# A change to a kernel

A Trainium2 kernel in raw Bass. Each change is traced through the code before it is run; then its result is given, and at the end why.

## The inputs

From the reference program:

~~~python
D_MODEL = 1024
BATCH = 1
SEQ = 256
DEPTH = 2
D_CONV = D_MODEL // 2
D_POOL = D_MODEL // 2
CONV_K = 31
POOL_WINDOWS = (2, 4, 8, 16)
N_POOL_GROUPS = len(POOL_WINDOWS)
POOL_GROUP = D_POOL // N_POOL_GROUPS
POOL_OUT_GROUP = D_MODEL // N_POOL_GROUPS
N_BRANCHES = 2
D_IN = 2 * D_CONV + D_POOL + N_BRANCHES * D_MODEL
N_EXPERT_GROUPS = 4
EXPERTS_PER_GROUP = 8
N_EXPERTS = N_EXPERT_GROUPS * EXPERTS_PER_GROUP
TOP_K = 2
D_EXPERT = D_MODEL // 4
N_MOD = 6
EPS = 1e-6
HEAD_DIM = 64
DIFF_HEADS = 4
DIFF_VDIM = 2 * HEAD_DIM
SB_HEADS = 8
DIFF_WIDTH = DIFF_HEADS * DIFF_VDIM
SB_WIDTH = SB_HEADS * HEAD_DIM
MIX_WIDTH = DIFF_WIDTH + SB_WIDTH
DIFF_QK = DIFF_HEADS * 2 * HEAD_DIM
SB_QK = SB_HEADS * HEAD_DIM
IN_WIDTH = 2 * DIFF_QK + DIFF_WIDTH + 2 * SB_QK + SB_WIDTH
Q_BLOCK = 128
PEER_HEADS = 8
N_KEYS = 128
N_EXPERTS_2 = N_KEYS * N_KEYS
PEER_TOPK = 16
HALF_Q = 128
QUERY_DIM = 2 * HALF_Q
TOKEN_CHUNK = 128
DEEPNORM_ALPHA = (2.0 * DEPTH) ** 0.25
LN_EPS = 1e-5
def setup_inputs(seed=0):
    out = dict(first_inputs(seed))
    for name, value in second_inputs(seed + 1).items():
        if name != "x":
            out[name + "_2"] = value
    return out
def setup_inputs(seed=0):
    import zlib
    import numpy as np
    out = dict(_drawn_inputs(seed))
    spreads = {}
    factors = {'conv_b': 3.312,
     'conv_ln_g': 2.701,
     'conv_ln_b': 4.582,
     'b_conv_out': 3.813,
     'b_router_group': 4.485,
     'b_router_expert': 4.693,
     'subln_g_2': 5.442}
    for name, (base, spread) in spreads.items():
        noise = np.random.default_rng([zlib.crc32(name.encode()), seed]).standard_normal(out[name].shape)
        drawn = base * np.exp(spread * noise) if base else spread * noise
        out[name] = __import__('jax').numpy.asarray(drawn.astype(out[name].dtype))
    for name, factor in factors.items():
        out[name] = (out[name] * factor).astype(out[name].dtype)
    return out
~~~

## The kernel

This version passes the check below. Parts that the changes do not touch are left out, as marked.

~~~python
import math
from contextlib import ExitStack
import concourse.bass as bass
import numpy as np
from concourse import mybir
F32 = mybir.dt.float32
BF16 = mybir.dt.bfloat16
F32R = mybir.dt.float32r
U32 = mybir.dt.uint32
I32 = mybir.dt.int32
ALU = mybir.AluOpType
ACT = mybir.ActivationFunctionType
AX = mybir.AxisListType
P = 128
D = 1024
T = 256
L = 2
KC = D // P
TH = T // P
CK = 31
DCONV = 512
CC = DCONV // P
# ... lines 23 to 25 left out
TOP = 2
# ... lines 27 to 29 left out
PH, PTOP, NK = 8, 16, 128
# ... lines 31 to 34 left out
SLOTS = 3
# ... lines 36 to 44 left out
IN2_T, WO_T, WQ_T, KEY_T, U_T = 12, 4, 8, 1, NK // 2
# ... lines 46 to 48 left out
J_KEY = J_WQ + WQ_T
J_U = J_KEY + KEY_T
J_V = J_U + U_T
TILES2 = J_V + U_T
TILES = L * (TILES1 + TILES2)
LIN2_T = IN2_T + WO_T + WQ_T
PAIRS2 = LIN2_T + 2 * U_T
# ... lines 56 to 67 left out
AT_TOKEN, AT_WEIGHT, AT_EXPERT, AT_N = 0, 1, 2, 32
assert len(MOE_ORDER) == 3 * STEPS and len(MOE_ORDER) % MOE_SLOTS == 0 and (2 * T - 1) // CAP == OVER
ADA_N = 512
ADA_COLS = 4 * ADA_N // P
ADA_GROUPS = 3
ADA_SLOTS = 4
ADA_STEP = 2
assert ADA_GROUPS * 4 * ADA_N == 6 * D
# ... lines 76 to 81 stand in the diff
UN_WO, UN_WQ, UN_SC, UN_U = 12, 16, 24, 32
UNITS2 = UN_U + U_T
BASE2 = L * UNITS1
PARTS1, PARTS2 = 6, 7
assert UNITS1 % LB == 0 and UNITS2 % LB == 0
def columns(parts):
    at, out = 0, {}
    for name, n in parts:
        out[name] = (at, at + n)
        at += n
    return out, at
COL1, NCOL1 = columns([("norm_g", KC), ("b_ada", 6 * KC), ("conv_w", CC * CK), ("conv_b", CC),
                       ("ln_g", CC), ("ln_b", CC), ("b_out", KC), ("pool_scale", KC), ("ffn_g", KC),
                       ("router_w", KC * NR), ("router_b", NR)])
COL2, NCOL2 = columns([("subln_g", 1), ("keep", 1), ("lambda_init", 1), ("ln1_g", KC), ("ln1_b", KC),
                       ("ln2_g", KC), ("ln2_b", KC), ("lam_q", 2 * HD), ("lam_k", 2 * HD)])
COLC, NCOLC = columns([("final_g", KC), ("c", KC)])
def program(nc, w_ada, wstream, w_moe, x_in, params1, params2, consts, inv_count, out):
    ctx = ExitStack()
    with ctx:
        def sb(name, shape, dt=F32):
            return ctx.enter_context(nc.sbuf_tensor(name, shape, dt))
        def sem(name):
            return ctx.enter_context(nc.semaphore(name))
        slot = [sb(f"slot{i}", [P, TILE]) for i in range(SLOTS)]
        w_hi = [sb(f"w_hi{i}", [P, HALF], F32R) for i in range(2)]
        w_lo = [sb(f"w_lo{i}", [P, HALF], F32R) for i in range(2)]
        arena = sb("arena", [P, NK, T])
        xT = sb("xT", [P, KC, T])
        iota = sb("iota", [P, 2 * T])
        ident = sb("ident", [P, P])
# ... lines 113 to 140 stand in the diff
        act_lo = [x_parts[:, 1, b, :] for b in range(2)]
        def par(t, cols, name):
            a, b = cols[name]
            return t[:, a:b]
        def area(at, n):
            return arena[:, at:at + n, :]
        def flat(at, n):
            return arena[:, at:at + n, :].rearrange("p a b -> p (a b)")
        FIRST_ADA = [flat(at, 8) for at in (24, 32, 40, 48, 64, 72, 80, 88)]
# ... lines 150 to 157 left out
        VPAD = flat(64, 5)[:, 0:CC * (T + CK - 1)].rearrange("p (c t) -> p c t", c=CC)
        UP, CV = area(69, 4), area(73, 4)
        PPAD = [flat(77 + 5 * i, 5)[:, 0:CC * (T + 16)].rearrange("p (c t) -> p c t", c=CC) for i in range(4)]
# ... lines 161 to 166 left out
        XAW = [flat(14, 1)[0:AT_N, b * P:(b + 1) * P] for b in range(2)]
# ... lines 168 to 170 left out
        PICK = flat(16, 8).rearrange("p (q h s) -> p q h s", q=TOP, h=TH)
        XS = flat(24, 18).rearrange("p (k s) -> p k s", k=KC)
        XW = [flat(42 + 4 * b, 4).rearrange("p (k s) -> p k s", k=KC) for b in range(2)]
        XA = flat(50, 3)[0:AT_N, 0:WINDOWS]
# ... lines 175 to 193 left out
        LAM_PRODUCTS = arena[:, 127, 0:2 * HD]
# ... lines 195 to 197 left out
        LN_STD, LN_SCALE, LN_SHIFT = (flat(8, 1)[:, 40 + 8 * i:42 + 8 * i] for i in range(3))
        ALPHA_I = iota[:, 3 * P:4 * P]
# ... lines 200 to 218 left out
        acc = ctx.enter_context(nc.psum_tensor("acc", [P, 4, 512], F32))
        duo = ctx.enter_context(nc.psum_tensor("duo", [P, 2, 512], F32))
        lin = [ctx.enter_context(nc.psum_tensor(f"lin{i}", [P, 512], F32))[:, :] for i in range(LB - 1)]
        lin.append(duo[:, 0, :])
        stat = duo[:, 1, :]
        accT = acc[:, :, :].rearrange("p b (c t) -> p (b c) t", c=2)
        ADA_SUM, ADA_TURNED = acc[:, 3, :], acc[:, 2, :]
        GATE_UP, TURNED = lin[0], lin[1]
        sb_bank = (lin[2], stat)
# ... lines 228 to 249 left out
        lin_free = sem("lin_free")
# ... lines 251 to 274 left out
        sc_done, smax_ready, e_ready = sem("sc_done"), sem("smax_ready"), sem("e_ready")
        att_ready, tr_done, tr_out = sem("att_ready"), sem("tr_done"), sem("tr_out")
        dpv_done, dpv_out, dsq_ready, dss_done = sem("dpv_done"), sem("dpv_out"), sem("dsq_ready"), sem("dss_done")
        dvar_ready, dstd_ready = sem("dvar_ready"), sem("dstd_ready")
        z_done, na_ready, l1_ready, lf_ready = sem("z_done"), sem("na_ready"), sem("l1_ready"), sem("lf_ready")
        lat_done, wl_ready, we_ready, ww_ready = sem("lat_done"), sem("wl_ready"), sem("we_ready"), sem("ww_ready")
        spv_done, spv_out = sem("spv_done"), sem("spv_out")
# ... lines 282 to 289 stand in the diff
        final_ready, stored = sem("final_ready"), sem("stored")
        def turned_bank(j):
            return lin[j][:, :] if j < LB else acc[:, 0, :]
        def ada_range(l):
            return (0 if l == 0 else ADA_GROUPS * l * KC), min(ADA_GROUPS * (l + 1), ADA_GROUPS * L - 1) * KC
        def ada_groups_of(l):
            first, last = ada_range(l)
# ... lines 297 to 299 left out
        def _(sp):
# ... lines 301 to 312 left out
            def stream(first, n):
                with sp.Fori(0, n) as i:
# ... lines 315 to 317 left out
            def expert_tile(l, i, at):
                s = i % MOE_SLOTS
                sp.wait_ge(moe_free[s], l * MOE_ROUNDS + i // MOE_SLOTS + 1)
                sp.dma_start(moe_slot[s], w_moe[at]).then_inc(moe_loaded[s], 16)
            for l in range(L):
# ... lines 323 to 329 left out
                for j in range(SLOTS, TILES1):
                    block1_tile(l, j)
                    at = first + ADA_SLOTS + ADA_STEP * (j - SLOTS)
                    for n in range(at, min(at + ADA_STEP, last)):
# ... lines 334 to 337 left out
                sp.sem_inc(ring_open, 1)
                first_over = MOE_AT[NE, 0]
                for i, (step, q) in enumerate(MOE_ORDER):
                    if i == first_over:
                        sp.wait_ge(over_ready, l + 1)
                        sp.sem_inc(ring_open, 1)
# ... lines 344 to 351 left out
        def _(pool):
            pool.dma_start(xT[:, :, :], x_in[:, :, :]).then_inc(x_loaded, 16)
            pool.dma_start(par1[:, 0:NCOL1], params1[0]).then_inc(par1_loaded, 16)
            pool.dma_start(invc[:, :, :], inv_count[:, :, :]).then_inc(inv_loaded, 16)
# ... lines 356 to 374 left out
            for l in range(L):
                pool.wait_ge(layer_end1, l + 1)
                if l >= 1:
                    pool.dma_start(par1[:, 0:NCOL1], params1[l]).then_inc(par1_loaded, 16)
# ... lines 379 to 383 left out
            with pool.Fori(0, L) as l:
                pool.wait_ge(layer_end2, l + 1)
                pool.dma_start(par2[:, 0:NCOL2], params2[l]).then_inc(par2_loaded, 16)
                for b in range(TH):
                    for h in range(DH):
                        nc.gpsimd.iota(ALIBI[:, h, b, :], [[-1, T]], base=b * P, channel_multiplier=1,
# ... lines 390 to 407 left out
        def _(pe):
            mm = nc.tensor.matmul
# ... lines 410 to 412 left out
            def column_sum(value, src, n):
                for k in range(n):
                    if k % (n // 2) == 0:
                        pe.wait_ge(stat_in, value * 2 - 1 + k // (n // 2))
                    last = mm(stat[:, 0:T], ones[:, :], src[:, k, :], start=(k == 0), stop=(k == n - 1))
                last.then_inc(stat_out, 1)
            def linear(count, j, rhs, unit, base_unit):
                w = loaded(count, j)
                pe.wait_ge(lin_free, base_unit + unit + 1)
                bank = lin[unit % LB]
                wv = w[:, :].rearrange("p (k n) -> p k n", k=KC)
                for n in range(2):
                    for k in range(KC):
                        last = mm(bank[:, n * T:(n + 1) * T], wv[:, k, n * P:(n + 1) * P], rhs[:, k, :],
                                  start=(k == 0), stop=(k == KC - 1))
                last.then_inc(slot_free[j % SLOTS], 1)
            for s in range(SLOTS):
                pe.sem_inc(slot_free[s], 1)
            for s in range(MOE_SLOTS):
                pe.sem_inc(moe_free[s], 1)
            pe.sem_inc(half_done, 2)
# ... lines 434 to 440 stand in the diff
            zero_row = zeros[:, 0:1].to_broadcast([P, 512])
            def open_acc():
                for b in range(4):
                    mm(acc[:, b, :], zeros[:, :], zero_row, start=True, stop=False)
            def close_acc(done):
                for b in range(4):
                    last = mm(acc[:, b, :], zeros[:, :], zero_row, start=False, stop=True)
                last.then_inc(done, 1)
            def half_tile(rings, c, j0, pairs, outs, closed, x_low=None, x_first=False):
                pe.wait_ge(hi_ready, pairs * 2 + c + 1)
                hi, lo = w_hi[c % 2], w_lo[c % 2]
                def add(out_, w, x, start, stop):
                    a, b = (x, w) if x_first else (w, x)
                    return mm(out_, a, b, start=start, stop=stop)
                for out_, terms in outs:
                    for i, (cols_, x) in enumerate(terms):
                        add(out_, hi[:, cols_], x[0], start=(closed and i == 0), stop=False)
                if x_low is not None:
                    pe.wait_ge(act_lo_ready, x_low)
                for out_, terms in outs:
                    for cols_, x in terms:
                        last = add(out_, hi[:, cols_], x[1], start=False, stop=False)
                last.then_inc(hi_used, 1)
                if c % 2 == 0:
                    pe.wait_ge(split_ready, pairs + c // 2 + 2)
                else:
                    j = j0 + c // 2
                    pe.wait_ge(slot_free[j % SLOTS], rings + j // SLOTS + 2)
                for out_, terms in outs:
                    for i, (cols_, x) in enumerate(terms):
                        last = add(out_, lo[:, cols_], x[0], start=False, stop=(closed and i == len(terms) - 1))
                last.then_inc(half_done, 1)
            def gather_bank(k):
                return acc[:, k % 7, :] if k % 7 < 4 else lin[k % 7 - 4]
            def whole_x(k):
                return slice(k * P, (k + 1) * P), (x_hi[:, k, :], x_lo[:, k, :])
            def ada_part(group, k, tile, closed):
                if k == 0:
                    pe.wait_ge(ada_rows, group)
                for g in range(4):
                    last = mm(ADA_SUM[32 * g:32 * g + 32, :], c_wide[:, k, :], tile[:, g * ADA_N:(g + 1) * ADA_N],
# ... lines 482 to 490 left out
            def ada_tiles(first, last):
                for n in range(first, last):
# ... lines 493 to 495 left out
                    if k == KC - 1:
                        mm(ADA_SUM[:, :], zeros[:, :], zero_row, start=False, stop=True).then_inc(ada_summed, 1)
# ... lines 498 to 502 left out
            for l in range(L):
                rings = l * (TILES1 // SLOTS)
                units = l * UNITS1
                column_sum(l * 4 + 1, SQ, KC)
                pe.wait_ge(h_ready, l + 1)
                for j in range(IN_T):
                    linear(rings, J_IN + j, H, j, units)
                    at = ada_range(l)[0] + ADA_STEP * j
# ... lines 511 to 519 left out
                for g in range(CC):
                    pe.wait_ge(lin_free, units + UN_POOL + g + 1)
                    bank = lin[(UN_POOL + g) % LB]
# ... lines 523 to 525 left out
                    last.then_inc(slot_free[J_POOL % SLOTS] if g == CC - 1 else part_done, 1)
                pe.wait_ge(cvs_ready, l + 1)
                for j in range(CONV_T):
                    w = loaded(rings, J_CONV + j)[:, :].rearrange("p (k n) -> p k n", k=CC)
                    for half in range(2):
                        u = UN_CONV + 2 * j + half
                        pe.wait_ge(lin_free, units + u + 1)
# ... lines 533 to 543 left out
                pe.wait_ge(lin_free, units + UN_ROUT + 1)
# ... lines 545 to 561 left out
                mm(stat[:, 2 * NE:3 * NE], ones[:, :], oh[:, NE:2 * NE], start=False, stop=True).then_inc(counted, 1)
# ... lines 563 to 569 left out
                pe.wait_ge(lin_free, units + UNITS1 + LB)
# ... lines 571 to 612 left out
                def down(p, read=None):
                    pe.wait_ge(act_t_ready, l * MOE_PAIRS + p + 1)
                    pe.wait_ge(y_lo_ready, l * MOE_PAIRS + p)
                    for n in range(2):
                        for k in range(2):
                            for h in halves_of_pair(p):
# ... lines 619 to 621 left out
                                at = k * D + n * 512
# ... lines 623 to 649 left out
            with pe.Fori(0, L) as l:
                rings = l * (TILES2 // SLOTS) + L * (TILES1 // SLOTS)
                units = l * UNITS2 + BASE2
                stat0 = l * 4 + (L * 4 + 1)
                pairs = l * PAIRS2
# ... lines 655 to 658 left out
                def split_values(t):
                    bank = lin[t % LB]
# ... lines 661 to 667 left out
                    mm(bank[:, :], zeros[:, :], zero_row, start=False, stop=True).then_inc(values_done, 1)
                pe.wait_ge(alpha_made, 1)
                pe.wait_ge(x2_ready, l + 1)
                for j in range(IN2_T):
                    pe.wait_ge(lin_free, units + j + 1)
# ... lines 673 to 684 left out
                def sb_scores(hh):
                    if hh >= 2:
                        pe.wait_ge(wl_ready, l * SH + hh - 1)
                    bank, r, c = sb_bank[hh % 2], sb_rows(hh), hh // 2
                    mm(bank[:, 0:T], SKT[r, c, 0:P], SQT[r, c, :], start=True, stop=True)
                    mm(bank[:, T:SW], SKT[r, c, P:T], SQT[r, c, P:T], start=True, stop=True).then_inc(z_done, 1)
                def sb_later(hh):
                    pe.wait_ge(lf_ready, l * SH + hh + 1)
                    bank = sb_bank[hh % 2]
                    mm(bank[:, 0:T], later[:, :], LS[:, hh, 0:T], start=True, stop=False)
                    mm(bank[:, P:T], ones[:, :], LS[:, hh, T:SW], start=False, stop=True)
                    mm(bank[:, T:SW], later[:, :], LS[:, hh, T:SW], start=True, stop=True).then_inc(lat_done, 1)
                pe.wait_ge(lin_free, units + IN2_T + LB)
# ... lines 698 to 722 left out
                for w4 in range(2):
                    for hh in range(4 * w4, 4 * w4 + 4):
                        pe.wait_ge(ww_ready, l * SH + hh + 1)
                        o, c = sb_bank[w4][sb_rows(hh), :], hh // 2 % 2
                        mm(o[:, c * T:(c + 1) * T], SV[:, 0, hh * HD:(hh + 1) * HD], WW[:, hh, 0:T],
                           start=True, stop=False)
                        last = mm(o[:, c * T + P:(c + 1) * T], SV[:, 1, hh * HD:(hh + 1) * HD],
# ... lines 730 to 732 left out
                for q in range(2):
                    last = mm(acc[:, 2 + q, :], ones[:, :], DSQ[:, 2 * q:2 * q + 2, :], start=True, stop=True)
                last.then_inc(dss_done, 1)
                def residual():
                    open_acc()
                    for th in range(TH):
                        for k in range(KC):
                            mm(acc[:, 2 * th + k // 4, k % 4 * P:(k % 4 + 1) * P], xT[:, k, th * P:(th + 1) * P],
                               ALPHA_I, start=False, stop=False)
                def token_outs(parts):
                    return [(acc[:, 2 * th + half, :], [(slice(half * 512, (half + 1) * 512), parts(th))])
# ... lines 744 to 758 left out
                for t in range(WO_T):
                    for n in range(2):
                        k = 2 * t + n
                        half_tile(rings, 2 * (J_WO + t) + n, 0, pairs,
# ... lines 763 to 767 left out
                for t in range(J_WQ, J_WQ + WQ_T):
                    pe.wait_ge(lin_free, units + t + 1)
                    split_linear(t)
                pe.wait_ge(lin_free, units + UN_SC + LB)
                w = loaded(rings, J_KEY)[:, :].rearrange("p (s n) -> p s n", s=HP)
                for s in range(8):
                    th, q = divmod(s, 4)
                    pe.wait_ge(lin_free, units + UN_SC + s + 1)
                    for a in range(4):
                        hp = 4 * q + a
                        last = mm(lin[(UN_SC + s) % LB][:, a * P:(a + 1) * P], QT[:, hp, th * P:(th + 1) * P],
# ... lines 779 to 792 stand in the diff
                        a = q * TH + th
# ... lines 794 to 815 stand in the diff
                    for a in range(2):
                        outs = token_outs(lambda th: (act_hi[a][:, th * P:(th + 1) * P],
                                                      act_lo[a][:, th * P:(th + 1) * P]))
                        half_tile(rings + i, 2 * j + a, J_V, pairs_u + i * SLOTS + U_T, outs, False,
                                  l * (2 * U_T) + i * (2 * SLOTS) + (2 * j + a + 1), x_first=True)
                with pe.Fori(0, U_T // SLOTS) as i:
                    for s in range(SLOTS):
                        v_tile(s, i)
                v_tile(U_T - 1, 0)
                close_acc(acc_done)
                ln_turn(1)
        @block.scalar
        def _(act):
            A = nc.scalar.activation
            def gather_bank(k):
# ... lines 831 to 837 stand in the diff
                act.wait_ge(hi_used, number + c + 1)
                if c % 2 == 0:
                    act.wait_ge(split_ready, pairs + c // 2 + 1)
                else:
                    act.wait_ge(slot_free[(j - 1) % SLOTS], rings + (j - 1) // SLOTS + 2)
# ... lines 843 to 848 stand in the diff
                act.wait_ge(half_done, number + 2)
            def unit1(l, u):
                part = {14: 1, 15: 2, 16: 3, UN_CONV: 4, UN_CONV + 2: 5, UN_ROUT: 6}
                if u in part:
                    act.wait_ge(part_done, l * PARTS1 + part[u])
                elif u < UN_POOL:
                    tile_through(l * (TILES1 // SLOTS), J_IN + u)
# ... lines 856 to 861 left out
                return lin[u % LB]
            def unit2(l, u):
# ... lines 864 to 868 left out
                elif u < UN_SC:
                    halves_done(l * (2 * PAIRS2) + (2 * u + 2))
                else:
                    tile_through(count, J_KEY)
                return lin[u % LB]
# ... lines 874 to 876 left out
            act.sem_inc(lin_free, LB)
            act.wait_ge(small_loaded, 16)
            A(c_act[:, :], par(cst, COLC, "c"), ACT.Silu).then_inc(c_ready, 1)
            def ada_rows_out(group):
                act.wait_ge(ada_summed, group + 1)
                act.wait_ge(ada_turned, group)
                A(ADA_ROWS, ADA_SUM, ACT.Copy).then_inc(ada_rows, 1)
            def ada_mods_out(group):
                act.wait_ge(ada_turned, group + 1)
                A(mods[:, group * ADA_COLS:(group + 1) * ADA_COLS].rearrange("p (g c) -> p g c", g=4),
                  ADA_TURNED.rearrange("p (c g r) -> p g c r", c=4, g=4)[:, :, :, 0], ACT.Copy).then_inc(mods_ready, 1)
            ada_rows_out(0)
            ada_mods_out(0)
            for l in range(L):
                units = l * UNITS1
# ... lines 892 to 894 left out
                for j, dst in enumerate(dsts):
                    func = ACT.Copy if j in (0, 2, 4, 5) else ACT.Sigmoid
                    A(dst, unit1(l, j)[:, :].rearrange("p (c t) -> p c t", c=2), func).then_inc(lin_free, 1)
                    at = ada_range(l)[0] + ADA_STEP * j
                    if at % KC == 0 and j > 0 and at <= ada_range(l)[1]:
                        ada_mods_out(at // KC)
                    if (at + ADA_STEP) % KC == 0 and at + ADA_STEP <= ada_range(l)[1]:
                        ada_rows_out((at + ADA_STEP) // KC)
                    if j == VAR_AT:
                        root(l * 3 + 2, VAR, RSTD)
                        act.wait_ge(cvn_ready, l + 1)
                        g, b = par(par1, COL1, "ln_g"), par(par1, COL1, "ln_b")
                        for k in range(CC):
# ... lines 908 to 910 left out
                for j in range(4):
                    bank = unit1(l, UN_POOL + j)
                    for n in range(2):
                        last = A(YB[:, 2 * j + n], bank[:, n * T:(n + 1) * T], ACT.Identity,
                                 scale=ps[:, 2 * j + n:2 * j + n + 1])
                    last.then_inc(lin_free, 1)
                bo = par(par1, COL1, "b_out")
                for j in range(4):
                    bank = unit1(l, UN_CONV + j)
# ... lines 920 to 922 left out
                    last.then_inc(lin_free, 1)
                for j in range(4):
                    bank = unit1(l, UN_OUT + j)
                    for n in range(2):
                        m = 2 * KC + 2 * j + n
                        last = A(TMP1[:, 2 * j + n], bank[:, n * T:(n + 1) * T], ACT.Identity,
                                 scale=mod[:, m:m + 1])
                    last.then_inc(lin_free, 1)
                root(l * 3 + 3, VAR, RSTD)
                A(RT[:, 0:TH * NR], unit1(l, UN_ROUT)[:, 0:TH * NR], ACT.Copy).then_inc(lin_free, 1)
                act.wait_ge(rl_ready, l * 2 + 1)
                A(RT[:, 100:108], RT[:, 100:108], ACT.Exp).then_inc(re_ready, 1)
                for b in range(4):
                    act.wait_ge(tok_turned, l * 4 + b + 1)
                    A(XTOK[0][:, b * 512:(b + 1) * 512], acc[:, b, :], ACT.Copy).then_inc(tok_hi, 1)
# ... lines 938 to 940 left out
                A(XA[:, 0:2 * T], stat[0:AT_N, :], ACT.Copy).then_inc(attr_out, 1)
                for k in range(KC):
                    act.wait_ge(gathered, l * KC + k + 1)
                    A(XS[:, k, 0:2 * T], gather_bank(k), ACT.Copy).then_inc(gather_out, 1)
                def y_high(p):
# ... lines 946 to 948 left out
                    A(Y_HI[:, :], duo[:, :, :].rearrange("p b n -> p (b n)"), ACT.Identity,
                      scale=slot_w[:, p % 2:p % 2 + 1]).then_inc(y_hi_ready, 1)
                for p in range(MOE_PAIRS):
# ... lines 952 to 959 left out
                    A(BACK, TURNED[:, 0:2 * P + 4], ACT.Copy).then_inc(act_t_ready, 1)
# ... lines 961 to 966 left out
            with act.Fori(0, L) as l:
                units = l * UNITS2 + BASE2
                rings = l * (TILES2 // SLOTS) + L * (TILES1 // SLOTS)
                pairs = l * PAIRS2
                high_part(rings, 0, 0, pairs)
                high_part(rings, 1, 0, pairs)
                for j in range(IN2_T):
                    high_part(rings, 2 * j + 2, 0, pairs)
                    high_part(rings, 2 * j + 3, 0, pairs)
                    bank = unit2(l, j)[:, :].rearrange("p (c t) -> p c t", c=2)
# ... lines 977 to 981 left out
                    A(dst, bank, ACT.Copy).then_inc(lin_free, 1)
                act.wait_ge(lam_in, l + 1)
                A(lamb[:, 2:4], lamb[:, 0:2], ACT.Exp).then_inc(lam_exp, 1)
                def ln_normalized(n, name_g, name_b):
                    root(L * 3 + 1 + l * 2 + n + 1, LN_STD, LN_STD)
                    act.wait_ge(ln_scaled, l * 2 + n + 1)
                    A(ZN[:, 1, :], acc[:, 2:4, :].rearrange("p b n -> p (b n)"), ACT.Identity,
                      scale=LN_SCALE[:, 1:2], bias=LN_SHIFT[:, 1:2]).then_inc(far_ready, 1)
                    g, b = par(par2, COL2, name_g), par(par2, COL2, name_b)
                    for k in range(KC):
                        act.wait_ge(ln_turned, l * 8 + n * 4 + k // 2 + 1)
                        last = A(xT[:, k, :], turned_bank(k // 2)[:, k % 2 * T:(k % 2 + 1) * T], ACT.Identity,
                                 scale=g[:, k:k + 1], bias=b[:, k:k + 1])
                        if k % 2 == 1:
                            last.then_inc(x_chunks, 1)
                        elif n == 0:
                            last.then_inc(lin_free, 1)
# ... lines 999 to 1006 left out
                def move(d):
                    b, h = divmod(d, DH)
                    act.wait_ge(tr_done, l * 8 + d + 1)
                    A(ATT_T[:, h, 0:b + 1, b * P:(b + 1) * P],
                      lin[d % 2][:, 0:(b + 1) * P].rearrange("p (k q) -> p k q", k=b + 1),
                      ACT.Copy).then_inc(tr_out, 1)
# ... lines 1013 to 1030 left out
                A(DIFF, accT[:, 0:4, :], ACT.Copy).then_inc(dpv_out, 1)
                for w4 in range(2):
                    act.wait_ge(spv_done, l * 2 + w4 + 1)
                    A(MIXT[:, 4 + 2 * w4:6 + 2 * w4], sb_bank[w4][:, :].rearrange("p (c t) -> p c t", c=2),
                      ACT.Copy).then_inc(spv_out, 1)
                act.wait_ge(dvar_ready, l + 1)
                A(DRS, DRS, ACT.Sqrt).then_inc(dstd_ready, 1)
                for j in range(WO_T):
                    high_part(rings, 2 * (J_WO + j) + 2, 0, pairs)
                    high_part(rings, 2 * (J_WO + j) + 3, 0, pairs)
                ln_normalized(0, "ln1_g", "ln1_b")
                for j in range(WQ_T):
                    if j < WQ_T - 1:
                        high_part(rings, 2 * (J_WQ + j) + 2, 0, pairs)
                        high_part(rings, 2 * (J_WQ + j) + 3, 0, pairs)
                    else:
                        high_part(rings, 0, J_U, pairs + LIN2_T)
                    A(QT[:, 2 * j:2 * j + 2], unit2(l, UN_WQ + j)[:, :].rearrange("p (c t) -> p c t", c=2),
                      ACT.Copy).then_inc(lin_free, 1)
                for s in range(8):
                    th, q = divmod(s, 4)
                    A(SC[th][:, 4 * q:4 * q + 4, :],
                      unit2(l, UN_SC + s)[:, :].rearrange("p (a n) -> p a n", a=4),
                      ACT.Copy).then_inc(lin_free, 1)
                pairs = l * PAIRS2 + LIN2_T
                def gelu(j, i):
                    halves_done(pairs * 2 + i * 6 + (2 * j + 2))
                    A(arena[:, bass.ds(i * 6 + 2 * j, 2), :],
                      lin[(UN_U + j) % LB][:, :].rearrange("p (c t) -> p c t", c=2), ACT.Gelu).then_inc(lin_free, 1)
                def u_steps(i):
                    for s in range(SLOTS):
                        high_part(rings + i, 2 * s + 1, J_U, pairs + i * 3)
                        high_part(rings + i, 2 * s + 2, J_U, pairs + i * 3)
                        gelu(s, i)
                def gelu_table():
                    A(lamb[:, 10:11], ones[:, 0:1], ACT.Gelu)
                gelu_table()
                with act.Fori(0, HEAD - 1) as i:
                    u_steps(i)
                act.wait_ge(bl_ready, l + 1)
                A(BE, BE, ACT.Exp).then_inc(be_ready, 1)
                gelu_table()
# ... lines 1073 to 1101 stand in the diff
            act.wait_ge(final_ready, 1)
            act.dma_start(out[:, :, :], xT[:, :, :]).then_inc(stored, 16)
            act.wait_ge(stored, 16)
        @block.vector
        def _(dve):
            V = nc.vector
            TT, TS, STT = V.tensor_tensor, V.tensor_scalar, V.scalar_tensor_tensor
            def over(ap, n):
                return ap.to_broadcast([P, n, T])
# ... lines 1111 to 1122 left out
            def modulated(dst, gains, shifts):
                TT(dst, xT[:, :, :], over(RSTD, KC), ALU.mult)
                dve.drain()
                for k in range(KC):
                    if shifts is None:
# ... lines 1128 to 1130 left out
            def low_part(c, j, number, arena_col=None):
                dve.wait_ge(hi_ready, number + c + 1)
                if arena_col is not None:
                    TT(act_lo[c % 2].unsqueeze(1), arena[:, bass.ds(arena_col, 1), :], act_hi[c % 2].bitcast(F32).unsqueeze(1),
                       ALU.subtract).then_inc(act_lo_ready, 1)
                dve.wait_ge(half_done, number + c + 1)
                TT(w_lo[c % 2][:, :], slot[j % SLOTS][:, (c % 2) * HALF:(c % 2 + 1) * HALF], w_hi[c % 2][:, :].bitcast(F32),
                   ALU.subtract).then_inc(slot_free[j % SLOTS] if c % 2 else split_ready, 1)
            dve.sem_inc(split_ready, 1)
# ... lines 1140 to 1142 left out
            V.tensor_copy(c_wide[:, :, :], c_act[:, :].unsqueeze(2).to_broadcast([P, KC, 32])).then_inc(wide_ready, 1)
            dve.wait_ge(x_loaded, 16)
            dve.wait_ge(consts_made, 1)
            for l in range(L):
                units = l * UNITS1
                def moved(u):
                    dve.wait_ge(lin_free, units + u + 1 + LB)
# ... lines 1150 to 1152 left out
                bias = par(par1, COL1, "b_ada")
                def modulation(a, b, q, name, groups):
# ... lines 1155 to 1158 left out
                    STT(gain[:, q * KC:(q + 1) * KC], mod[:, s:s + KC], 1.0, par(par1, COL1, name), ALU.add, ALU.mult)
# ... lines 1160 to 1214 left out
                TT(CVN, CVN, over(RSTD, CC), ALU.mult).then_inc(cvn_ready, 1)
# ... lines 1216 to 1330 left out
                at = RT2[:, 352:480].rearrange("p (q h e) -> p q h e", q=TOP, h=TH)
# ... lines 1332 to 1436 left out
            def ln_statistics(done, root_value):
                dve.wait_ge(acc_done, done)
# ... lines 1439 to 1452 left out
            def ln_split(done):
                for j in range(4):
                    dve.wait_ge(x_chunks, done + j + 1)
                    last = split_x(xT, slice(2 * j, 2 * j + 2))
                return last
            with dve.Fori(0, L) as l:
                units = l * UNITS2 + BASE2
                stat0 = l * 4 + (L * 4 + 1)
                root0 = l * 2 + (L * 3 + 1)
                def moved2(u):
                    dve.wait_ge(lin_free, units + u + 1 + LB)
                number = l * (2 * PAIRS2)
# ... lines 1465 to 1556 left out
                number = l * (2 * PAIRS2) + 2 * LIN2_T
# ... lines 1558 to 1579 left out
                def routing():
                    for th in range(TH):
# ... lines 1582 to 1584 left out
                        for h in range(PH):
                            TT(CAND[:, h, :].rearrange("p (a b) -> p a b", a=16),
                               tv[:, h, 0, :].unsqueeze(2).to_broadcast([P, 16, 16]),
                               tv[:, h, 1, :].unsqueeze(1).to_broadcast([P, 16, 16]), ALU.add)
# ... lines 1589 to 1592 left out
                        TT(BE[:, th], BV, BV[:, :, 0:1].to_broadcast([P, PH, PTOP]), ALU.subtract)
# ... lines 1594 to 1600 left out
                        for q in range(2):
                            for h in range(PH):
                                TT(EQH[:, h], iota[:, 0:16].unsqueeze(1).to_broadcast([P, 16, 16]),
                                   BF[:, q, 16 * h:16 * h + 16].unsqueeze(2).to_broadcast([P, 16, 16]), ALU.is_equal)
# ... lines 1605 to 1607 left out
                            for h in range(PH):
                                TT(EQH[:, h], EQH[:, h], TOPF[:, h, q, :].unsqueeze(1).to_broadcast([P, 16, 16]),
# ... lines 1610 to 1621 left out
                HEAD_C = HEAD * 6 - 1
                for c in range(HEAD_C):
                    low_part(c, J_U + c // 2, number)
                    next(work, None)
                    next(work, None)
                    if c == HEAD_C - 6:
                        assert next(work, "done") == "done"
                        dve.drain().then_inc(bl_ready, 1)
                dve.wait_ge(be_ready, l + 1)
                V.tensor_reduce(BS, BE, AX.X, ALU.add)
                dve.drain()
                V.reciprocal(BS, BS)
                dve.drain()
                for th in range(TH):
                    TT(picks[:, 2, th, :].rearrange("p (h j) -> p h j", h=PH), BE[:, th],
# ... lines 1637 to 1670 stand in the diff
                for c in range(U_T // SLOTS * 6, 2 * U_T):
                    low_part(c, J_V + c // 2, number + 2 * U_T, c)
                ln_statistics(l * 2 + 2, root0 + 2)
                ln_split(l * 8 + 4).then_inc(x2_ready, 1)
                dve.drain().then_inc(layer_end2, 1)
            dve.drain().then_inc(final_ready, 1)
def kernel(**inputs):
    import concourse.bacc as _bacc
    from concourse.bass_utils import run_bass_kernel_spmd as _run
    f = {k: np.asarray(v) for k, v in inputs.items()}
# ... lines 1681 to 1685 left out
    def k_tiles(w, order=None):
        n = w.shape[1] // 256
        t = w.reshape(-1, P, n, 256).transpose(2, 1, 0, 3).reshape(n, P, -1)
        return t if order is None else t[order]
    stream = np.zeros((TILES, P, TILE), f32)
    at = 0
    def put(t):
        nonlocal at
        stream[at:at + t.shape[0], :, 0:t.shape[2]] = t
        at += t.shape[0]
    def halved(t):
        return t.reshape(-1, P, KC, 2, P).transpose(0, 1, 3, 2, 4).reshape(-1, P, TILE)
    for l in range(L):
        put(k_tiles(f["w_in"][l], [0, 2, 1, 3] + list(range(4, 14))))
        put(f["pool_w"][l].transpose(1, 0, 2).reshape(1, P, -1))
        put(f["w_conv_out"][l].reshape(CC, P, 2, 512).transpose(2, 1, 0, 3).reshape(2, P, -1))
        put(k_tiles(f["w_out"][l]))
    for l in range(L):
# ... lines 1704 to 1708 left out
        u = f["expert_u_2"][l].reshape(P, U_T, 2, KC, P)
        put(u.transpose(1, 4, 2, 3, 0).reshape(U_T, P, -1))
        v = f["expert_v_2"][l].reshape(P, U_T, 2 * D)
        put(v.transpose(1, 0, 2))
    assert at == TILES
    par1 = np.stack([np.concatenate([
        cols(f["mixer_norm_g"][l]), cols(f["b_ada"][l]),
        f["conv_w"][l].T.reshape(CC, P, CK).transpose(1, 0, 2).reshape(P, -1), cols(f["conv_b"][l]),
# ... lines 1717 to 1749 left out
~~~

## The check

Each version is built for the chip and then run in the instruction-level simulator with its race detector on. The run must end, and the outputs must be finite and agree with the reference within bounds. A version can fail by a data race, a semaphore race, a deadlock, NaN or inf, wrong values, a read of memory that it has not written, or a refusal by the build. The simulator fills memory that was never written with NaN and refuses most reads of bytes that still belong to an earlier tile.

## Change 1, to the kernel above

~~~diff
--- before.py
+++ after.py
@@ -76,6 +76,17 @@
 assert TILES1 % SLOTS == 0 and TILES2 % SLOTS == 0
 HEAD = 13
 G4 = T // 4
+HOTS = 2
+C_TAIL = 2 * SLOTS * HEAD
+C_GATES = C_TAIL + 3
+GROUPS_AT = {}
+for _g in range(G4):
+    GROUPS_AT.setdefault(C_GATES + _g // 4 * 3 + (0, 1, 2, 2)[_g % 4], []).append(_g)
+assert max(GROUPS_AT) == 2 * U_T
+def tokens_gated(tile):
+    return 4 * sum(len(gs) for c, gs in GROUPS_AT.items() if c <= 2 * tile + 2)
+def columns_filled(c):
+    return (c - 3) // 2 * 2 + 2
 LB = 3
 UN_POOL, UN_CONV, UN_OUT, UN_ROUT = 14, 18, 22, 26
 UNITS1 = 27
@@ -113,28 +124,28 @@
         ones = sb("ones", [P, P])
         later = sb("later", [P, P])
         zeros = sb("zeros", [P, P], BF16)
-        par1 = sb("par", [P, max(NCOL1, NCOL2)])
+        par1 = sb("par", [P, max(NCOL1, NCOL2 + T)])
         par2 = par1
         cst = sb("cst", [P, NCOLC])
         c_act = sb("c_act", [P, KC])
-        c_wide = sb("c_wide", [P, KC, 32])
         mods = sb("mods", [P, L * 6 * KC])
         mod = sb("mod", [P, 6 * KC])
         gain = sb("gain", [P, 2 * KC])
-        picksT = sb("picksT", [P, 3, T])
-        invc = sb("invc", [P, CC, T])
-        attr = sb("attr", [P, TH, TOP, AT_N])
+        slotsT = iota[:, P:3 * P].bitcast(BF16).rearrange("p (q t) -> p q t", q=2)
+        gatesT = par1[:, NCOL2:NCOL2 + T]
         expect = sb("expect", [P, MOE_PAIRS])
         table = sb("table", [P, STEPS + 1 + OVER + 1], I32)
         slot_w = sb("slot_w", [P, 2])
         lamb = sb("lamb", [P, 16])
         rsm = sb("rsm", [P, 16])
         REGION = nc.sbuf_usable_end // 32 * 32 - 4 * 2 * KC * T
-        assert nc.sbuf_base <= REGION
         x_parts = nc.alloc_sbuf_tensor_at("x_parts", [P, 2, KC, T], F32R, offset=REGION)
-        HOTS = 3
-        hot = nc.alloc_sbuf_tensor_at("hot", [P, HOTS, 2, 4, P], F32, offset=REGION)
-        gated_hot = nc.alloc_sbuf_tensor_at("gated_hot", [P, 2, 4, P], F32, offset=REGION + 4 * HOTS * 8 * P)
+        SHARED = REGION - 4 * HOTS * 8 * P
+        assert nc.sbuf_base <= SHARED
+        hot = nc.alloc_sbuf_tensor_at("hot", [P, HOTS, 2, 4, P], F32, offset=SHARED)
+        invc = nc.alloc_sbuf_tensor_at("invc", [P, CC, T], F32, offset=SHARED)
+        c_wide = nc.alloc_sbuf_tensor_at("c_wide", [P, KC, 32], F32, offset=SHARED + 4 * CC * T)
+        attr = nc.alloc_sbuf_tensor_at("attr", [P, TH, TOP, AT_N], F32, offset=SHARED + 4 * (CC * T + KC * 32))
         ada_home = nc.alloc_sbuf_tensor_at("ada_home", [P, 2, TILE], F32, offset=REGION)
         x_hi, x_lo = x_parts[:, 0], x_parts[:, 1]
         act_hi = [x_parts[:, 0, b, :] for b in range(2)]
@@ -282,8 +293,9 @@
         bl_ready, be_ready = sem("bl_ready"), sem("be_ready")
         routed = sem("routed")
         ptr_done, ptr_out = sem("ptr_done"), sem("ptr_out")
-        hot_ready, scaled_hot = sem("hot_ready"), sem("scaled_hot")
+        hot_ready, scaled_hot, applied = sem("hot_ready"), sem("scaled_hot"), sem("applied")
         g_done, gated = sem("g_done"), sem("gated")
+        gelu_ready = sem("gelu_ready")
         acc_done, ln_scaled = sem("acc_done"), sem("ln_scaled")
         near_ready, far_ready = sem("near_ready"), sem("far_ready")
         ln_turned, x_chunks = sem("ln_turned"), sem("x_chunks")
@@ -434,7 +446,6 @@
             pe.sem_inc(hi_used, 2)
             for s in range(ADA_SLOTS):
                 pe.sem_inc(ada_free[s], 1)
-            pe.sem_inc(g_done, 2)
             pe.wait_ge(consts_made, 1)
             pe.wait_ge(zeros_made, 1)
             pe.wait_ge(wide_ready, 1)
@@ -779,14 +790,14 @@
                                   w[:, hp, :], start=True, stop=True)
                     last.then_inc(slot_free[J_KEY % SLOTS] if s == 7 else part_done, 1)
                 pairs_u = pairs + LIN2_T
-                def u_tile(j, i):
-                    pe.wait_ge(lin_free, units + i * SLOTS + (UN_U + j + 1))
-                    for a in range(2):
-                        half_tile(rings + i, 2 * j + a, J_U, pairs_u + i * SLOTS,
-                                  [(lin[(UN_U + j) % LB][:, a * T:(a + 1) * T], [whole_x(k) for k in range(KC)])], True)
+                def u_half(c, i):
+                    out_ = lin[(UN_U + c // 2) % LB][:, c % 2 * T:(c % 2 + 1) * T]
+                    half_tile(rings + i, c, J_U, pairs_u + i * SLOTS, [(out_, [whole_x(k) for k in range(KC)])], True)
                 with pe.Fori(0, HEAD) as i:
                     for s in range(SLOTS):
-                        u_tile(s, i)
+                        pe.wait_ge(lin_free, units + i * SLOTS + (UN_U + s + 1))
+                        u_half(2 * s, i)
+                        u_half(2 * s + 1, i)
                 pe.wait_ge(routed, l + 1)
                 for q in range(3):
                     for th in range(TH):
@@ -794,22 +805,20 @@
                         last = nc.tensor.transpose(acc[:, 2 + a // 4, (a % 4) * P:(a % 4 + 1) * P],
                                                    picks[:, q, th, :], ident[:, :])
                 last.then_inc(ptr_done, 1)
-                with pe.Fori(HEAD, U_T // SLOTS) as i:
-                    for s in range(SLOTS):
-                        u_tile(s, i)
-                u_tile(U_T - 1, 0)
-                def gate_group(g, i):
-                    n = l * G4 + i * 6 + g
-                    pe.wait_ge(scaled_hot, n + 1)
+                def gate_group(g):
+                    pe.wait_ge(scaled_hot, l * G4 + (g + 1))
+                    if g >= 4:
+                        pe.wait_ge(applied, l * G4 + (g - 3))
                     for t in range(4):
-                        last = mm(acc[:, g % HOTS, t * P:(t + 1) * P], gated_hot[:, g % 2, t, :],
+                        last = mm(acc[:, g % 4, t * P:(t + 1) * P], hot[:, g % HOTS, 0, t, :],
                                   hot[:, g % HOTS, 1, t, :], start=True, stop=True)
                     last.then_inc(g_done, 1)
-                with pe.Fori(0, G4 // 6) as i:
-                    for g in range(6):
-                        gate_group(g, i)
-                for g in range(G4 // 6 * 6, G4):
-                    gate_group(g, 0)
+                for c in range(C_TAIL, 2 * U_T):
+                    if c % 2 == 0:
+                        pe.wait_ge(lin_free, units + (UN_U + c // 2 + 1))
+                    u_half(c % 6, c // 6)
+                    for g in GROUPS_AT.get(c + 1, []):
+                        gate_group(g)
                 pe.wait_ge(gated, l + 1)
                 residual()
                 def v_tile(j, i):
@@ -831,7 +840,7 @@
                 return acc[:, k % 7, :] if k % 7 < 4 else lin[k % 7 - 4]
             def tile_through(rings, j):
                 act.wait_ge(slot_free[j % SLOTS], rings + j // SLOTS + 2)
-            def high_part(rings, c, j0, pairs, arena_col=None):
+            def high_part(rings, c, j0, pairs, arena_col=None, final=None):
                 j = j0 + c // 2
                 number = pairs * 2
                 act.wait_ge(w_loaded[j % SLOTS], (rings + j // SLOTS + 1) * 16)
@@ -843,6 +852,8 @@
                 last = A(w_hi[c % 2][:, :], slot[j % SLOTS][:, (c % 2) * HALF:(c % 2 + 1) * HALF], ACT.Copy)
                 if arena_col is not None:
                     act.wait_ge(half_done, number + c + 1)
+                    if final is not None:
+                        act.wait_ge(gated, final)
                     last = A(act_hi[c % 2].unsqueeze(1), arena[:, bass.ds(arena_col, 1), :], ACT.Copy)
                 last.then_inc(hi_ready, 1)
             def halves_done(number):
@@ -1073,29 +1084,34 @@
                 with act.Fori(HEAD - 1, HEAD) as i:
                     u_steps(i)
                 act.wait_ge(ptr_done, l + 1)
-                A(picksT[:, 0:2, :], acc[:, 2, :].rearrange("p (q t) -> p q t", q=2), ACT.Copy)
-                A(picksT[:, 2, :], acc[:, 3, 0:T], ACT.Copy).then_inc(ptr_out, 1)
-                with act.Fori(HEAD, U_T // SLOTS) as i:
-                    u_steps(i)
-                high_part(rings, 2 * U_T - 1, J_U, pairs)
-                gelu(U_T - 1, 0)
-                def scale_group(g, i):
-                    n = l * G4 + i * 6 + g
-                    act.wait_ge(hot_ready, n + 1)
-                    act.wait_ge(g_done, n + 1)
+                A(slotsT, acc[:, 2, :].rearrange("p (q t) -> p q t", q=2), ACT.Copy)
+                A(gatesT, acc[:, 3, 0:T], ACT.Copy).then_inc(ptr_out, 1)
+                def gelu_parts(t):
+                    done = tokens_gated(t)
+                    bank = lin[(UN_U + t) % LB][:, :].rearrange("p (c t) -> p c t", c=2)
+                    halves_done(pairs * 2 + 2 * t + 2)
+                    if done > 0:
+                        last = A(bank[:, :, 0:done], bank[:, :, 0:done], ACT.Gelu)
+                    if done < T:
+                        last = A(arena[:, 2 * t:2 * t + 2, done:T], bank[:, :, done:T], ACT.Gelu)
+                    last.then_inc(gelu_ready, 1)
+                def scale_group(g):
+                    act.wait_ge(hot_ready, l * G4 + (g + 1))
                     for t in range(4):
-                        last = A(gated_hot[:, g % 2, t, :], hot[:, g % HOTS, 0, t, :], ACT.Identity,
-                                 scale=picksT[:, 2, bass.ds(i * 24 + (4 * g + t), 1)])
+                        last = A(hot[:, g % HOTS, 0, t, :], hot[:, g % HOTS, 0, t, :], ACT.Identity,
+                                 scale=gatesT[:, 4 * g + t:4 * g + t + 1])
                     last.then_inc(scaled_hot, 1)
-                with act.Fori(0, G4 // 6) as i:
-                    for g in range(6):
-                        scale_group(g, i)
-                for g in range(G4 // 6 * 6, G4):
-                    scale_group(g, 0)
-                act.wait_ge(gated, l + 1)
+                for c in range(C_TAIL, 2 * U_T):
+                    if c + 1 < 2 * U_T:
+                        high_part(rings, c + 1, J_U, pairs)
+                    if c % 2 == 0 and c > C_TAIL:
+                        gelu_parts(c // 2 - 1)
+                    for g in GROUPS_AT.get(c + 1, []):
+                        scale_group(g)
+                gelu_parts(U_T - 1)
                 with act.Fori(0, U_T // SLOTS) as i:
                     for c in range(2 * SLOTS):
-                        high_part(rings + i, c, J_V, pairs + i * 3 + U_T, i * 6 + c)
+                        high_part(rings + i, c, J_V, pairs + i * 3 + U_T, i * 6 + c, l + 1 if c == 0 else None)
                 for c in range(U_T // SLOTS * 6, 2 * U_T):
                     high_part(rings, c, J_V, pairs + U_T, c)
                 ln_normalized(1, "ln2_g", "ln2_b")
@@ -1637,34 +1653,42 @@
                        BS[:, th].unsqueeze(2).to_broadcast([P, PH, PTOP]), ALU.mult)
                 dve.drain().then_inc(routed, 1)
                 low_part(HEAD_C, J_U + HEAD_C // 2, number)
-                with dve.Fori(HEAD, U_T // SLOTS) as i:
-                    for c in range(2 * SLOTS):
-                        low_part(c, J_U + c // 2, number + i * 6)
-                for c in range(U_T // SLOTS * 6, 2 * U_T):
-                    low_part(c, J_U + c // 2, number)
-                def hot_rows(g, i):
-                    at = bass.ds(i * 24 + 4 * g, 4)
+                def hot_rows(g):
                     TT(hot[:, g % HOTS], iota[:, 0:P].unsqueeze(1).unsqueeze(1).to_broadcast([P, 2, 4, P]),
-                       picksT[:, 0:2, at].unsqueeze(3).to_broadcast([P, 2, 4, P]), ALU.is_equal)\
+                       slotsT[:, :, 4 * g:4 * g + 4].unsqueeze(3).to_broadcast([P, 2, 4, P]), ALU.is_equal)\
                         .then_inc(hot_ready, 1)
-                def apply_gates(g, i):
-                    dve.wait_ge(g_done, l * G4 + i * 6 + g + 3)
-                    a = arena[:, :, bass.ds(i * 24 + 4 * g, 4)]
-                    TT(a, a, acc[:, g % HOTS, :].rearrange("p (t n) -> p n t", t=4), ALU.mult)
-                dve.wait_ge(ptr_out, l + 1)
-                dve.wait_ge(lin_free, units + UNITS2 + LB)
-                V.memset(lamb[:, 8:9], 0.0)
-                for g in range(HOTS):
-                    hot_rows(g, 0)
-                with dve.Fori(0, G4 // 6) as i:
-                    for g in range(6):
-                        apply_gates(g, i)
-                        hot_rows(g + HOTS, i)
-                for g in range(G4 // 6 * 6, G4):
-                    apply_gates(g, 0)
-                    if g + HOTS < G4:
-                        hot_rows(g + HOTS, 0)
-                dve.drain().then_inc(gated, 1)
+                def apply_gates(g, filled):
+                    dve.wait_ge(g_done, l * G4 + (g + 1))
+                    a = arena[:, :, 4 * g:4 * g + 4]
+                    gate = acc[:, g % 4, :].rearrange("p (t n) -> p n t", t=4)
+                    last = TT(a[:, 0:filled], a[:, 0:filled], gate[:, 0:filled], ALU.mult)
+                    if filled < NK:
+                        last = V.tensor_copy(a[:, filled:NK], gate[:, filled:NK])
+                    last.then_inc(applied, 1)
+                def gated_columns(t):
+                    dve.wait_ge(gelu_ready, l * (U_T - C_TAIL // 2) + (t - C_TAIL // 2 + 1))
+                    done = tokens_gated(t)
+                    if done > 0:
+                        a = arena[:, 2 * t:2 * t + 2, 0:done]
+                        bank = lin[(UN_U + t) % LB][:, :].rearrange("p (c t) -> p c t", c=2)
+                        TT(a, a, bank[:, :, 0:done], ALU.mult).then_inc(lin_free, 1)
+                    else:
+                        dve.sem_inc(lin_free, 1)
+                for c in range(C_TAIL, 2 * U_T + 2):
+                    if c < 2 * U_T:
+                        low_part(c, J_U + c // 2, number)
+                    if c == C_TAIL:
+                        dve.wait_ge(ptr_out, l + 1)
+                        for g in range(HOTS):
+                            hot_rows(g)
+                    if c % 2 == 1 and c >= C_TAIL + 3:
+                        gated_columns((c - 3) // 2)
+                    for g in GROUPS_AT.get(c, []):
+                        apply_gates(g, columns_filled(c))
+                        if g + HOTS < G4:
+                            hot_rows(g + HOTS)
+                    if c == 2 * U_T:
+                        dve.drain().then_inc(gated, 1)
                 with dve.Fori(0, U_T // SLOTS) as i:
                     for c in range(2 * SLOTS):
                         low_part(c, J_V + c // 2, number + i * 6 + 2 * U_T, i * 6 + c)
~~~

### Trace

1. Hunks in order.
 - Constants: HOTS=2, C_TAIL=78, C_GATES=81, map GROUPS_AT, `tokens_gated`, `columns_filled`.
 - Memory: `par1` is widened. `slotsT` lies over `iota[:, P:3P]` and `gatesT` over the tail of `par1`. `picksT` and `gated_hot` go. `hot` moves below REGION, over `invc`, `c_wide` and `attr`.
 - Semaphores: `applied` and `gelu_ready` are new. The two initial increments of `g_done` go.
 - PE: the tail of U is unrolled, with gate groups in acc banks g%4.
 - ACT: `high_part` gets `final`; `gelu_parts` and an in-place `scale_group` are new.
 - DVE: `apply_gates`, `gated_columns` and an interleaved loop to c=129. `lin_free` for tiles 39..63 moves from ACT to DVE.

2. Space. New `hot`: 2·8·128·4 = 8192 bytes. Removed sb tensors: c_wide 1024, picksT 3072, invc 4096, attr 512, in all 8704. NCOL1 is 8+48+124+4+4+4+8+8+8+288+36 = 540 with NR=36; NCOL2 is 1+1+1+32+128+128 = 291, plus 256 gives 547. Growth is 28 bytes before padding. Net is 8192+28−8704 = −484, so padding of a few tens of bytes still leaves the assert satisfied. Overlay: 4096+1024+512 = 5632, under 8192.

3. Do the overlays hold live data? `invc`, `c_wide` and `attr` have printed uses in setup and block 1 only, and `hot` is first written in block 2, after a chain through `x2_ready` and `routed`. `gatesT` starts at column 291, while the layer's DMA writes `par1[:, 0:NCOL2]`. For `iota[:, P:3P]`, the printed block 2 readers take 0:16, 0:P and 3P:4P. Readers in omitted lines cannot be judged. Slot values up to 127 are exact in bf16, and 256 fp32 words hold 512 bf16 values. The mixed-dtype compare converts on load.

4. GROUPS_AT. g=0→81, 1→82, 2 and 3→83, 4→84, 5→85, 6 and 7→86, 63→81+45+2=128. The assert holds. tokens_gated(39)=0, (40): c≤82 gives 8, (63)=256. columns_filled(81)=80, (82)=80, (83)=82, (128)=126.

5. Is every arena element multiplied once? A group at c multiplies columns below filled and copies gates above. For tile t, groups at c≤2t+2 have filled≤2t, so they leave a gate in columns 2t and 2t+1. `gelu_parts(t)` keeps those tokens in PSUM and puts the rest in the arena; `gated_columns(t)` at c=2t+3 multiplies. Later groups find GELU there. Tile 63: all 256 tokens go through PSUM, handled at c=129. Values agree.

6. Does ACT's arena write meet a DVE copy? Tokens done:T belong to groups at c≥2t+3, and DVE enters those only after `dve.wait_ge(gelu_ready, ...)` for tile t. Groups before that use tokens below done. Disjoint. Tiles 0..38 were written earlier on ACT than the awaited increment.

7. `gelu_ready` counts. ACT increments for t=39 at c=80 through t=62 at c=126, then 63: 25 per layer, equal to U_T−39. DVE waits for 1..25. `lin_free` still gets one per tile. DVE's first follows ACT's tile 38 through `gelu_ready`, and ACT's next comes after later DVE work, so the two sources are ordered.

8. PSUM banks. u_half(c%6, c//6) gives bank (32+(c%6)//2)%3, equal to (32+c//2)%3 since 6//2=3. For c=84 (tile 42) PE needs tile 39 freed, done at DVE c=81. The gate of g=4 into acc[0] needs `applied`≥1, so group 0 was read. Acc 2 and 3 hold the transposes; `scaled_hot` for group 2 follows ACT's evacuation. `gated` precedes `residual()`. Different engines never share a bank unordered.

9. Deadlock. At c, PE needs ACT's high_part(c) from c−1 and DVE's low_part(c). ACT at c waits for half c−1 and for hot_rows(g), issued after apply(g−2). For g=7, at ACT c=85, apply(5) is at DVE c=85, whose `g_done` comes from PE c=84 and whose `gated_columns(41)` needs ACT c=84. For g=3, apply(1) is at 82, with ACT at c=82. The start: low_part(77) follows `routed`, PE finishes the head, transposes, ACT evacuates, DVE passes `ptr_out`. The last V-side wait on `gated` needs DVE c=128 and PE c=127. No cycle. The removed initial g_done increments match the removed ACT wait, and DVE now waits g+1.

10. The hot slot. hot_rows(g+2) follows apply_gates(g), which waited `g_done`, so PE has read both halves and ACT's in-place scale is over. `gatesT` is written and read on ACT; `hot_ready` comes back through `ptr_out`, so completion is ordered.

11. `act_hi` overlays `x_hi`. V's half 0 writes x_hi[:,0]. half_done number+1 alone leaves U half 127 open, but `act.wait_ge(gated, final)` follows g_done of groups issued after half 127, and PE completes in order. `gated` fires before gated_columns(63); columns 126 and 127 are read only at V halves 126 and 127, which depend on DVE work queued after it.

12. Same-engine read after write on DVE. `V.tensor_copy(a[:, filled:NK], ...)` of group 7 at c=86 is read by gated_columns(42) at c=87 with no drain. Does a semaphore cover it? gelu_ready for t=42 follows scaling of group 7, whose hot_rows(7) came after apply(5); groups 6 and 7 are not covered. Between them lie hot_rows(9) and the TT of low_part(87). The Trainium skill's Vector engine page, on DRAIN, says that such a read is stale when consecutive, and that one intervening DVE operation removes it. Two intervene here. Values are therefore safe, but a detector demanding an explicit drain could object; the printed code uses `dve.drain()` freely elsewhere. At c=128 a drain happens to stand before gated_columns(63).

13. Operand rules. GELU writes fp32 into PSUM, legal for ScalarE. Every new DVE op has at most one PSUM input. Broadcasts have three free dims. The bf16 bitcast starts at an even byte address. PE reads only SBUF.

14. Weighing. Counts, banks, overlays and values close. The riskiest new access is gated_columns reading gates copied by recent DVE operations; it is closed by the intervening `hot_rows` and `low_part` operations rather than by a semaphore. That, plus unseen readers of `iota[:, P:3P]`, is the residual risk. The forecast is a pass, with a data race as the chief alternative.

Verdict before the run: it passes the check (chance of passing: 66 in 100).

### Result

The version failed with a data race.

~~~text
RaceCondition: Single-core race (core 0)
READ(arena) without proper synchronization with prior op WRITE(arena) which is DVE instruction #1556, but this READ is only synchronized with DVE instructions through #1554.
Prior Instruction I-16740 : DVE TensorCopy out=[dt.float32@arena_set+20480:[[32768, 128], [256, 48], [1, 4]]] in=[dt.float32@acc_set+80:[[2048, 128], [1, 48], [128, 4]]]  update:S[applied]++1
Current Instruction I-16761 : DVE TensorTensor wait:S[gelu_ready]>=R[DVE_tmp_16758] out=[dt.float32@arena_set+20480:[[32768, 128], [256, 2], [1, 8]]] in=[dt.float32@arena_set+20480:[[32768, 128], [256, 2], [1, 8]], dt.float32@lin0_set:[[512, 128], [256, 2], [1, 8]]] op=AluOpType.mult  update:S[lin_free]++1
~~~

## Trying a fix

Step 12 found this fault and dismissed it. Write #1556 is group 0's `V.tensor_copy` into columns 80 to 127; the read is `gated_columns(40)`, tokens 0:8, and its `gelu_ready` wait covers DVE only through #1554. Intervening operations do not count; every such read needs a drain.

~~~diff
--- before.py
+++ after.py
@@ -1670,4 +1670,5 @@
                     done = tokens_gated(t)
                     if done > 0:
+                        dve.drain()
                         a = arena[:, 2 * t:2 * t + 2, 0:done]
                         bank = lin[(UN_U + t) % LB][:, :].rearrange("p (c t) -> p c t", c=2)
~~~

The drain stands before the multiply of every tile from 40 to 63, so all gate copies queued earlier are finished, the group of the preceding step included. It changes no semaphore count, takes no space and waits on no other engine, so no cycle can form. The remaining risk is a fault hidden behind the first one: left-out readers of `iota[:, P:3 * P]`, or an overlay of `hot`. That leaves a pass likely. Chance of passing: 84 in 100.

The patched version passed the check.

The run confirms that the drain orders the reported read and that the check finds no second fault; the patched version was not run on a chip. It cures the fault. "every such read needs a drain" is too strong: a wait on `applied` for `done // 4` groups of the layer would order it too, and tile 63 already has the drain at c=128.

## Why change 1 failed

The deciding rule is the check's: program order on DVE does not synchronize a later read. Before the change, `apply_gates` multiplied each token's arena columns once, after all GELU writes, so it read no DVE result. On a chip, the Trainium skill's Vector engine page measured that one intervening DVE op removes the stale read, which points to a checker-only failure; a measurement, not a guarantee, and not run here.

The trace in hindsight. Step 12 reached the right kind of pair, group 7's copy read by `gated_columns(42)`, and found that `gelu_ready` leaves groups 6 and 7 uncovered. It then closed with "Two intervene here. Values are therefore safe", using a measurement about stale values on silicon to answer a check that asks for ordering. Step 14 repeated this and called the access "closed by the intervening" operations.

The printed code showed the need: `V.tensor_reduce(BS, BE, AX.X, ALU.add)`, `dve.drain()`, `V.reciprocal(BS, BS)`, `dve.drain()`, and the drain after the first TT in `modulated`. The trace noted that drains are used freely and did not apply the convention.

Step 2 took NR=36 without a printed definition. The recounts of GROUPS_AT, filled columns and the 25 `gelu_ready` increments hold.

To carry over. When a rewrite makes one DVE instruction read what an earlier DVE instruction wrote, look for a drain or a wait whose increment follows that write's completion; intervening DVE operations may save the values on trn2 but do not satisfy the race detector.
